# A change to a kernel

A Trainium2 kernel in raw Bass. Each change is traced through the code before it is run; then its result is given, and at the end why.

## The inputs

From the reference program:

~~~python
D_MODEL = 1024
BATCH = 1
SEQ = 256
DEPTH = 1
EPS = 1e-6
HG_HEADS = 8
HG_KDIM = 128
HG_VDIM = 128
HG_CHUNK = 64
HG_WIDTH_K = HG_HEADS * HG_KDIM
HG_WIDTH_V = HG_HEADS * HG_VDIM
MLA_HEADS = 8
MLA_Q_RANK = 384
MLA_KV_RANK = 256
MLA_NOPE = 128
MLA_ROPE = 64
MLA_VDIM = 128
MLA_QK_DIM = MLA_NOPE + MLA_ROPE
ROPE_THETA = 10000.0
Q_BLOCK = 128
N_BRANCH = 2
IN_SPLITS = (HG_WIDTH_K, HG_WIDTH_K, HG_WIDTH_V, HG_WIDTH_V, MLA_Q_RANK, MLA_KV_RANK, MLA_ROPE, D_MODEL, D_MODEL)
IN_COLS = sum(IN_SPLITS)
N_GROUPS = 8
EXPERTS_PER_GROUP = 8
N_EXPERTS = N_GROUPS * EXPERTS_PER_GROUP
TOP_K_IN_GROUP = 2
EXPERT_FF = 512
MOE_BLOCK = 128
HEAD_DIM = 64
MOBA_HEADS = 8
MOBA_BLOCK = 256
MOBA_TOPK = 3
MOBA_Q_CHUNK = 8
DSA_HEADS = 8
DSA_TOPK = 256
DSA_Q_CHUNK = 16
IDX_HEADS = 8
IDX_DIM = 64
MEM_LEN = 256
X_HEADS = 4
X_HEAD_DIM = 128
RMS_EPS = 1e-6
N_BRANCH_2 = 3
MOBA_W = MOBA_HEADS * HEAD_DIM
DSA_W = DSA_HEADS * HEAD_DIM
X_W = X_HEADS * X_HEAD_DIM
NEG_INF = -jnp.inf
def setup_inputs(seed=0):
    out = dict(first_inputs(seed))
    for name, value in second_inputs(seed + 1).items():
        if name != "x":
            out[name + "_2"] = value
    return out
def setup_inputs(seed=0):
    import zlib
    import numpy as np
    out = dict(_drawn_inputs(seed))
    spreads = {}
    factors = {'hg_out_norm_w': 3.606,
     'mla_q_norm_w': 8.0,
     'mla_kv_norm_w': 6.854,
     'router_group_b': 3.869,
     'router_expert_b': 8.0,
     'g_in_2': 5.936,
     'b_merge_2': 8.0,
     'g_mem_2': 8.0}
    for name, (base, spread) in spreads.items():
        noise = np.random.default_rng([zlib.crc32(name.encode()), seed]).standard_normal(out[name].shape)
        drawn = base * np.exp(spread * noise) if base else spread * noise
        out[name] = __import__('jax').numpy.asarray(drawn.astype(out[name].dtype))
    for name, factor in factors.items():
        out[name] = (out[name] * factor).astype(out[name].dtype)
    return out
~~~

## The kernel

This version passes the check below. Parts that the changes do not touch are left out, as marked.

~~~python
from contextlib import ExitStack
import numpy as np
import concourse.bass as bass
from concourse import mybir
F32 = mybir.dt.float32
F32R = mybir.dt.float32r
I32 = mybir.dt.int32
U32 = mybir.dt.uint32
ALU = mybir.AluOpType
ACT = mybir.ActivationFunctionType
AX = mybir.AxisListType
P = 128
S = 256
NT = S // P
D = 1024
KC = D // P
EPS = 1e-6
NEG = -1e30
USED = -3e38
SLOTS = 4
SLOT = 4096
HH = 8
XH = 4
HG_SCALE = 128 ** -0.5
MLA_Q, MLA_KV, MLA_ROPE = 384, 256, 64
MLA_SCALE = 192 ** -0.5
NG, NE_G, FF = 8, 8, 512
NEXP = NG * NE_G
CAP = 32
EG = 4
GROUPS = NEXP // EG
SEL = 128
TOPK = 64
LEVELS = [1, 2, 4, 8, 16, 32, 64]
C_ID, C_EPS, C_VEC, C_CAUS, C_LEV = 0, 128, 136, 336, 464
C_TRI = C_LEV + 128 * (len(LEVELS) + 1)
C_ONE, C_IOTA, C_IOTA8, C_INVF, C_COS, C_SIN, C_REV8 = (C_TRI + x for x in (128, 256, 288, 296, 328, 392, 456))
NCONST = C_REV8 + 8
# ... lines 39 to 55 left out
    half = 32
# ... lines 57 to 77 left out
def units_2():
    u = [("iq", 4096), ("ikw", 4608), ("dq", 2048), ("dv", 3072), ("dk", 2560), ("mv", 1024), ("mq", 0),
         ("dg", 3584), ("mk", 512), ("mg", 1536)]
    u = [(n, "w_in_2", c, 72 if n == "ikw" else 512, 8) for n, c in u]
    u += [("xq", "w_in_2", 4680, 512, 8), ("xg", "w_in_2", 5192, 512, 8)]
    u += [(f"gl{i}", "w_in_2", 5704 + 512 * i, 512, 8) for i in range(6)]
    u += [("um", "w_up_moba_2", 0, 1024, 4), ("ud", "w_up_dsa_2", 0, 1024, 4), ("ux", "w_up_cross_2", 0, 1024, 4)]
    u += [(f"w2{i}", "w_out_2", 512 * i, 512, 8) for i in range(2)]
    return u
UNITS_1, UNITS_2 = units_1(), units_2()
UNITS_MEM = [("xk", "w_mem_kv_2", 0, 512, 8), ("xva", "w_mem_kv_2", 512, 256, 8), ("xvb", "w_mem_kv_2", 768, 256, 8)]
CAUSAL = [(0, 0, 8, 1), (1, 0, 4, 2), (1, 4, 4, 2)]
CROSS = [(0, 0, 4, 2), (1, 0, 4, 2)]
CHUNKS = [("mla", c) for c in CAUSAL] + [("dsa", c) for c in CAUSAL] + [("moba", c) for c in CAUSAL] + \
         [("cross", c) for c in CROSS]
def slots(kind, nh):
    return list(range(nh)) if kind == "cross" else [*range(0, nh, 2), *range(1, nh, 2)]
def level_blocks(n):
    if n < 6:
        return [(32 * j, 32 * j, 32) for j in range(4)]
    if n == 6:
        return [(64 * j, 64 * j + 32, 32) for j in range(2)]
    return [(32 * j, 64, 64) for j in range(2)]
def in_pairs(kind, nh):
    at = list(enumerate(slots(kind, nh)))
    return at if kind == "cross" else [at[i + n] for i in range(nh // 2) for n in (0, nh // 2)]
def index_at(i, nk):
    return i % 2, (i // 2) * nk
def plan():
    p = []
    def proj(*names):
        p.extend(("proj", n, "P") for n in names)
    def soft(g):
        p.extend([("scores", g, "A"), ("soft", g, "")])
# ... lines 112 to 219 left out
PLAN = plan()
USE, FULL_AT = {}, {}
def count_uses():
    n = dict.fromkeys(("P0", "P1", "A", "B"), 0)
    turn = 0
    for name, arg, regions in PLAN:
        use = {}
        for r in regions:
            if r == "P":
                r, turn = f"P{turn}", 1 - turn
            n[r] += 1
            use[r] = n[r]
        USE[name, arg] = use
count_uses()
SEQ = {g: n for n, g in enumerate(arg for name, arg, _ in PLAN if name == "scores")}
AT = {n: g for g, n in SEQ.items()}
STEP_UNIT = {f"uq{i}{c}": f"uq{i}" for i in range(2) for c in "np"}
STEP_UNIT |= {n: "ukv" for n in ("kn0", "kn1", "vm0", "vm1")}
STEP_UNIT |= {f"u{c}{i}": f"u{c}" for c in "mdx" for i in range(2)}
LAST = {"uq0": "uq0p", "uq1": "uq1p", "ukv": "vm1", "um": "um1", "ud": "ud1", "ux": "ux1"}
CHUNKS_G = [("w1", 0), ("w1", 1), ("w3", 0), ("w3", 1), ("w2", 0), ("w2", 1)]
NC_G = len(CHUNKS_G)
PAIRS = GROUPS // 2
def build(nc, ins, out):
    with ExitStack() as ctx:
        def sb(name, shape, dt=F32):
            return ctx.enter_context(nc.sbuf_tensor(name, shape, dt))
        def sem(name):
            return ctx.enter_context(nc.semaphore(name))
        ring = sb("ring", [P, SLOTS, SLOT])
        X = sb("X", [P, NT, D])
        consts = sb("consts_sb", [P, NCONST])
        arena = sb("arena", [P, 14 * 2048])
        small = sb("small", [P, 512])
# ... lines 254 to 261 left out
        def area(a, *shape, off=0):
            n = int(np.prod(shape))
            ap = arena[:, a * 2048 + off:a * 2048 + off + n]
            if len(shape) == 1:
                return ap
            names = "abcd"[:len(shape)]
            kw = {names[i]: shape[i] for i in range(len(shape))}
            return ap.rearrange(f"p ({' '.join(names)}) -> p {' '.join(names)}", **kw)
# ... lines 270 to 273 left out
        GA, GB, GH = area(9, KC, S), area(10, KC, S), area(11, NT, D)
        C = area(13, NT, 704)
# ... lines 276 to 295 left out
        L = area(12, NT, 72)
        lrow = area(12, NT, 8, off=256)
        PAD = NEXP + EG
# ... lines 299 to 303 left out
        xm, xo = area(0, NT, D), area(5, NT, D)
        xT_mid, junk, junk2 = area(10, KC, S), area(12, NT, D), area(2, NT, D)
# ... lines 306 to 321 left out
        gl = [area(0, KC, S), area(1, KC, S), area(2, KC, S)]
        wrow, wrow_f = consts[:, C_LEV:C_TRI], area(8, D, off=1024)
        ps = {"P0": ctx.enter_context(nc.psum_tensor("psP0", [P, 1024], F32)),
              "P1": ctx.enter_context(nc.psum_tensor("psP1", [P, 1024], F32)),
              "A": ctx.enter_context(nc.psum_tensor("psA", [P, 1024], F32)),
              "B": ctx.enter_context(nc.psum_tensor("psB", [P, 1024], F32))}
# ... lines 328 to 330 left out
        full = {r: sem(f"full_{r}") for r in ps}
# ... lines 332 to 361 left out
        sel_ready, pos_step = sem("sel_ready"), sem("pos_step")
        selW_ready, selT_full, selT_copied = sem("selW_ready"), sem("selT_full"), sem("selT_copied")
        gathered, xs_ready = sem("gathered"), sem("xs_ready")
        gate_read, hid_ready, turned, hidT_ready = sem("gate_read"), sem("hid_ready"), sem("turned"), sem("hidT_ready")
        no_rows = sem("no_rows")
        y_copied, scattered, added = sem("y_copied"), sem("scattered"), sem("added")
        o_summed, index_added = sem("o_summed"), sem("index_added")
        weighed, mid_squares, mid_roots = sem("weighed"), sem("mid_squares"), sem("mid_roots")
        mid_ready = sem("mid_ready")
        ONE_UP = {"act": (gate_read, selT_copied, y_copied), "dve": (hid_ready, pos_step)}
        def one_up(e, name):
            for s in ONE_UP[name]:
                e.sem_inc(s, 1)
        stored = sem("stored")
        w2_tile, x_done, x_squared, x_rooted, x_out = (sem(n) for n in ("w2_tile", "x_done", "x_squared", "x_rooted", "x_out"))
        final_sums = sem("final_sums")
        block = ctx.enter_context(nc.Block())
        def wait_full(e, key, region=None):
            for r, n in USE[key].items():
                if region in (None, r):
                    e.wait_ge(full[r], n)
        def wait_empty(e, key, region=None):
            for r, n in USE[key].items():
                if region in (None, r):
                    e.wait_ge(empty[r], n)
        def region_of(key):
            return list(USE[key])[0]
        def may_fill(e, key, region=None):
            for r, n in USE[key].items():
                if region in (None, r) and n > 1:
                    e.wait_ge(empty[r], n - 1)
        def bc(ap, shape, axis):
            return ap.unsqueeze(axis).broadcast_to(shape)
        unit_at = {}
        for lands, units in ((landed, UNITS_1), (landed2, UNITS_2)):
            for n, u in enumerate(units):
                unit_at[u[0]] = (n % SLOTS, lands[n % SLOTS], 16 * (n // SLOTS + 1), u)
        def unit_ap(name):
            slot, _, _, (_, _, _, cols, kc) = unit_at[name]
            return ring[:, slot, 0:kc * cols].rearrange("p (k n) -> p k n", k=kc)
        def wait_unit(e, name):
            e.wait_ge(unit_at[name][1], unit_at[name][2])
        def chunk_stats(g):
            base = 64 + 24 * (SEQ[g] % 2)
            return [small[:, base + 8 * i:base + 8 * i + CHUNKS[g][1][2]] for i in range(3)]
        def chunk_of(c):
            return held[c % 4], chunk_in[c % 4]
        SCATTER = [(0, 0, 0), (0, 1, 512), (1, 0, 0), (1, 1, 512)]
# ... lines 410 to 412 left out
            def gather():
                for k in range(KC):
                    for t in range(NT):
                        mm = pe.matmul(zA[:, k * P:(k + 1) * P], xnf[:, t, k * P:(k + 1) * P],
                                       selA[:, t].rearrange("p j c -> p (j c)"), start=(t == 0), stop=(t == NT - 1))
                    if k % 4 == 3:
                        mm.then_inc(gathered, 1)
            def wait_chunk(pair, c):
                pe.wait_ge(chunk_in[c % 4], pair * 48 + 16 * (c // 4 + 1))
            def up(pair, c, z, x, half):
                wait_chunk(pair, c)
                for k in range(4):
                    for j in range(EG):
                        mm = pe.matmul(z[j * CAP:(j + 1) * CAP, :], x[:, 4 * half + k, j * CAP:(j + 1) * CAP],
                                       held[c % 4][:, k // 2, j, (k % 2) * 512:(k % 2 + 1) * 512],
                                       start=(half == 0 and k == 0), stop=(half == 1 and k == 3))
                mm.then_inc(used, 1)
# ... lines 430 to 444 left out
            def scatter(parts):
                for n in parts:
                    t, half, c = SCATTER[n]
                    pe.matmul(zA[:, c:c + 512], selTs[:, t * P:(t + 1) * P],
                              ysb[:, half * 512:(half + 1) * 512], start=True, stop=True).then_inc(scattered, 1)
# ... lines 450 to 457 left out
            def memory_keys(o):
                pe.wait_ge(xk_copied, o) if o else pe.wait_ge(xk_in, 16)
                for k in range(KC):
                    mm = pe.matmul(ps["B"][:, 768:1024], wxk[:, k, o * P:(o + 1) * P], memT[:, k, :],
                                   start=(k == 0), stop=(k == KC - 1))
                mm.then_inc(xk_made, 1)
            def memory_values(t):
                pe.wait_ge(xv_copied, t) if t else pe.wait_ge(xvb_in, 16)
                for k in range(KC):
                    mm = pe.matmul(ps["B"][:, 768:1024], memT[:, k, t * P:(t + 1) * P], wxvb[:, k],
                                   start=(k == 0), stop=(k == KC - 1))
                mm.then_inc(xv_made, 1)
# ... lines 470 to 522 left out
            def scatter_last(n):
                t, half, _ = SCATTER[n]
                pe.wait_ge(y_copied, last * 2 + half)
                pe.matmul(ps["AB"[t]][:, half * 512:half * 512 + 512], selTs[:, t * P:(t + 1) * P],
                          ysb[:, half * 512:(half + 1) * 512], start=True, stop=True).then_inc(scattered, 1)
            def turn_rows(n):
                t, half, _ = SCATTER[n]
                pe.wait_ge(added, last * 4 + (n + 1))
                for i in range(4 * half, 4 * half + 4):
                    tr = pe.transpose(ps["AB"[t]][:, i * P:(i + 1) * P], X[:, t, i * P:(i + 1) * P], ident)
                tr.then_inc(full["AB"[t]] if half else raw_half, 1)
# ... lines 534 to 546 left out
            def keys_copy(o):
                act.wait_ge(xk_made, o + 1)
                act.activation(xkT[:, o, :], ps["B"][:, 768:1024], ACT.Copy).then_inc(xk_copied, 1)
            def values_copy(t):
                act.wait_ge(xv_made, t + 1)
                act.activation(xvb[:, t, :], ps["B"][:, 768:1024], ACT.Copy).then_inc(xv_copied, 1)
# ... lines 553 to 589 left out
            def first_of(row, top, one):
                link(dve.tensor_reduce(top, row, AX.X, ALU.max))
                for t in range(NT):
                    x = dve.scalar_tensor_tensor(out=place[:, t, :], in0=row[:, t, :], scalar=top[:, t:t + 1], in1=rev8,
                                                 op0=ALU.is_equal, op1=ALU.mult)
                link(x)
                link(dve.tensor_reduce(first, place, AX.X, ALU.max))
                link(tt(one, rev2, bc(first, [P, NT, 8], 2), ALU.is_equal))
# ... lines 598 to 638 left out
        def select(dve, tt, columns):
            iota = consts[:, C_IOTA:C_IOTA + CAP].unsqueeze(1).unsqueeze(1).broadcast_to([P, NT, EG, CAP])
            p4 = pos[:, :, columns].unsqueeze(3).broadcast_to([P, NT, EG, CAP])
            tt(selA, iota, p4, ALU.is_equal).then_inc(sel_ready, 1)
# ... lines 643 to 646 left out
            def rows(it, x):
                for h in range(2):
                    dve.wait_ge(gathered, it * 2 + (h + 1))
                    tt(x[:, 4 * h:4 * h + 4, :], ps["A"][:, 512 * h:512 * h + 512].rearrange("p (k n) -> p k n", k=4),
                       bc(vec[:, V_FFN + 4 * h:V_FFN + 4 * h + 4], [P, 4, SEL], 2), ALU.mult).then_inc(xs_ready, 1)
            def add(it, *parts):
                for n in parts:
                    t, half, c = SCATTER[n]
                    dve.wait_ge(scattered, it * 4 + (n + 1))
                    dst = X[:, t, half * 512:(half + 1) * 512]
                    tt(dst, dst, ps["A"][:, c:c + 512], ALU.add).then_inc(added, 1)
# ... lines 658 to 680 left out
            def add_last(n):
                t, half, _ = SCATTER[n]
                dve.wait_ge(scattered, last * 4 + (n + 1))
                dst = X[:, t, half * 512:(half + 1) * 512]
                tt(dst, dst, ps["AB"[t]][:, half * 512:half * 512 + 512], ALU.add).then_inc(added, 1)
            def rows_copy(t):
                r = "AB"[t]
                wait_full(dve, ("norm", "mid"), r)
                tt(xT_mid[:, 4:KC, t * P:(t + 1) * P], ps[r][:, 512:1024].rearrange("p (k n) -> p k n", k=4),
                   bc(vec[:, V_MID + 4:V_MID + KC], [P, 4, P], 2), ALU.mult).then_inc(empty[r], 1)
# ... lines 691 to 701 left out
        def _(sp):
# ... lines 703 to 710 left out
            def load(units, n):
                name, tensor, c0, cols, kc = units[n]
                if n >= SLOTS:
                    prev = units[n - SLOTS][0]
                    key = ("proj", LAST.get(prev, prev))
                    r = region_of(key)
                    sp.wait_ge(full[r], USE[key][r])
                slot, land, _, _ = unit_at[name]
                dst = ring[:, slot, 0:kc * cols].rearrange("p (k n) -> p k n", k=kc)
                src = ins[f"u_{name}"].rearrange("p (k n) -> p k n", k=kc)
                sp.dma_start(dst, src).then_inc(land, 16)
# ... lines 722 to 731 left out
            sp.dma_start(wxk, ins["u_xk"].rearrange("p (k n) -> p k n", k=KC)).then_inc(xk_in, 16)
            wait_full(sp, ("scores", 2))
            sp.dma_start(wxvb, ins["u_xvb"].rearrange("p (k n) -> p k n", k=KC)).then_inc(xvb_in, 16)
            wait_full(sp, ("proj", "wb1"))
# ... lines 736 to 754 left out
            with sp.Fori(1, PAIRS) as q:
                pair_loads(0, q, False)
            sp.wait_ge(rounds_ready, 1)
            rounds = sp.value_load(ints[0:1, 2:3], min_val=0, max_val=S // CAP - 1) + 1
            with sp.If(rounds > 1):
                with sp.Fori(1, rounds) as r:
                    with sp.Fori(0, PAIRS) as q:
                        pair_loads(r, q, False)
            for n in range(len(UNITS_2)):
                if n < SLOTS:
                    sp.wait_ge(used, rounds * (GROUPS * NC_G) - (2 if n < 2 else 1))
                if UNITS_2[n][0] == "um":
                    sp.wait_ge(index_added, 6)
                    sp.dma_start(wrow_f, ins["g_final_2"].unsqueeze(0).broadcast_to([P, D])).then_inc(row_in, 16)
                load(UNITS_2, n)
            for n, (t, half) in enumerate(((0, 0), (0, 1), (1, 0), (1, 1))):
                part = slice(512 * half, 512 * half + 512)
                sp.wait_ge(x_out, n + 1)
                sp.dma_start(out[0, t * P:(t + 1) * P, part], xo[:, t, part]).then_inc(stored, 16)
            sp.wait_ge(stored, 64)
        @block.gpsimd
        def _(pool):
            pool.wait_ge(rounds_ready, 1)
            wait_full(pool, ("proj", "xva"))
            pool.memset(selTs, 0.0)
            pool.memset(ysb, 0.0).then_inc(no_rows, 1)
        @block.tensor
        def _(pe):
            def transposes(key, src_of, region, n, done=True):
                may_fill(pe, key, region)
                for i in range(n):
                    mm = pe.transpose(ps[region][:, i * P:(i + 1) * P], src_of(i), ident)
                mm.then_inc(full[region], 1)
            begun = {}
            def proj(key, name, lhs_of, rhs_of, kc, outs):
# ... lines 790 to 800 left out
                if stop_at == len(dsts) * kc:
                    mm.then_inc(full[r], 1)
            def rows_out(cols):
                return lambda z: [z[:, t * 512:t * 512 + cols] for t in range(NT)]
            def feats_out(z):
                return [z[:, c * S:(c + 1) * S] for c in range(4)]
            def feature_major(key, name, src, kc=8, c0=0, stride=P):
                w = unit_ap(STEP_UNIT.get(name, name))
                proj(key, name, lambda o, k: w[:, k, c0 + o * stride:c0 + o * stride + P],
                     lambda o, k: src[:, k, :], kc, feats_out)
            def token_major(key, name, src, kc=8, w=None, cols=512):
                w = unit_ap(name) if w is None else w
                proj(key, name, lambda o, k: src[:, k, o * P:(o + 1) * P],
                     lambda o, k: w[:, k], kc, rows_out(cols))
# ... lines 815 to 818 left out
            for name, arg, _ in PLAN:
# ... lines 820 to 829 left out
                elif name == "root_row":
# ... lines 831 to 834 left out
                    for t in range(NT):
                        mm = pe.matmul(ps[r][:, t * P:(t + 1) * P], row_of, diag[:, t, :], start=True, stop=True)
                    mm.then_inc(full[r], 1)
                elif name == "xT":
                    pass
                elif name == "proj" and arg == "wo1":
# ... lines 841 to 849 left out
                    for k in range(KC):
                        mm = pe.matmul(z[:, 512:1024], Y[:, k, P:S], w[:, k], start=(k == 0), stop=(k == KC - 1))
                        if k == 3:
                            pe.wait_ge(x_sum, 1)
                            may_fill(pe, ("xT", 1), "A")
                            for i in range(4, KC):
                                tr = pe.transpose(ps["A"][:, i * P:(i + 1) * P], X[:, 0, i * P:(i + 1) * P], ident)
                            tr.then_inc(full["A"], 1)
                    mm.then_inc(full[region_of(key)], 1)
                elif name == "proj" and arg == "rt":
# ... lines 860 to 862 left out
                    def logits(t):
                        for k in range(KC):
                            mm = pe.matmul(z[:, t * 512:t * 512 + 72], hT[:, k, t * P:(t + 1) * P], rtw[:, k],
                                           start=(k == 0), stop=(k == KC - 1))
                        return mm
# ... lines 868 to 872 left out
                    for i in range(4, KC):
                        tr = pe.transpose(ps["B"][:, i * P:(i + 1) * P], X[:, 1, i * P:(i + 1) * P], ident)
                    tr.then_inc(full["B"], 1)
                    wait_empty(pe, ("xT", 2))
                    logits(1).then_inc(full[region_of(key)], 1)
                elif name == "proj":
                    unit = STEP_UNIT.get(arg, arg)
# ... lines 880 to 887 left out
                        def columns_of(o, k):
                            if o == 0:
                                pe.wait_ge(xT_scaled, k + 1)
                            return xT_raw[:, k, :]
# ... lines 892 to 921 left out
                    elif arg == "wo0":
                        wait_empty(pe, ("proj", "wb1" if upto is None else "wb0"))
                        token_major(key, arg, Y)
                    elif arg in ("iq", "dq", "dk", "dv", "mq", "mk", "mv"):
                        if arg == "iq" and upto:
                            pe.wait_ge(raw_copied, upto // 8 + upto // 12)
                            wait_empty(pe, ("norm", "mid"), "A" if upto == 8 else "B")
                        if arg == "dq":
                            wait_empty(pe, ("root_row", "mid"))
                        token_major(key, arg, xT_mid if arg == "iq" else hT)
                    elif arg == "ikw":
                        token_major(key, arg, xT_mid, cols=72)
                    elif arg in ("xq", "mg", "dg", "xg") or arg[:2] == "gl":
                        feature_major(key, arg, hT)
                    elif arg == "xva":
                        wait_empty(pe, ("norm", "mem"))
                        token_major(key, arg, memT, w=wxva, cols=256)
                    elif arg[0] == "u":
                        kind = {"m": "mg", "d": "dg", "x": "xg"}[arg[1]]
                        last = {"m": 8, "d": 5, "x": 10}[arg[1]]
                        if arg[2] == "0":
                            wait_empty(pe, ("pv", last))
                        feature_major(key, arg, sg[kind], kc=4, c0=512 * int(arg[2]))
                    elif arg in ("w20", "w21"):
                        wait_empty(pe, ("proj", "ux0" if upto == 4 else "ux1"))
                        token_major(key, arg, gl[0])
                elif name == "level":
                    n = arg
                    if n:
                        pe.wait_ge(hg_ready, n + 1)
                    else:
                        pe.wait_ge(hg_ready, 1)
                    q, k = (lq, lk) if n else (hq, hk)
                    if n <= len(LEVELS):
                        for t, r in enumerate("AB"):
                            may_fill(pe, key, r)
                            for h in range(HH):
                                for row, col, width in level_blocks(n):
                                    mm = pe.matmul(ps[r][row:row + 32, h * P + col:h * P + col + width],
                                                   k[:, h, t * P + row:t * P + row + 32],
                                                   q[:, h, t * P + col:t * P + col + width], start=True, stop=True)
                            mm.then_inc(full[r], 1)
                    else:
                        may_fill(pe, key)
                        for h in range(HH):
                            mm = pe.matmul(ps["A"][:, h * P:(h + 1) * P], k[:, h, 0:P], q[:, h, P:S],
                                           start=True, stop=True)
                        mm.then_inc(full["A"], 1)
                elif name == "cnorm":
                    pe.wait_ge(normed, 2)
                    for t, r in enumerate("AB"):
                        transposes(key, lambda i, t=t: C[:, t, i * P:(i + 1) * P], r, 5)
                elif name == "hg_out":
# ... lines 975 to 978 left out
                    for t, r in enumerate("AB"):
                        may_fill(pe, key, r)
                        for h in range(HH):
# ... lines 982 to 984 left out
                            mm = pe.matmul(dst, hattn[:, t, h, :], hv[:, t, h * P:(h + 1) * P], start=(t == 0), stop=True)
                        mm.then_inc(full[r], 1)
                elif name == "hg_outT":
                    pe.wait_ge(o_done, 1)
                    for t, r in enumerate("AB"):
                        transposes(key, lambda i, t=t: hgo[:, t, i * P:(i + 1) * P], r, 8)
                elif name == "qkpT":
                    pe.wait_ge(roped, 3)
                    for t, r in enumerate("AB"):
                        may_fill(pe, key, r)
                        for i in range(4):
                            pe.transpose(ps[r][:, i * P:(i + 1) * P], qpe[:, t, i * P:(i + 1) * P], ident)
                        pe.transpose(ps[r][:, 4 * P:5 * P], kpe2[:, t, :], ident).then_inc(full[r], 1)
                elif name == "ropeT":
                    pe.wait_ge(roped, {"iq": 4, "ik": 5, "dq": 6, "dk": 7, "mq": 8, "mk": 9}[arg])
# ... lines 1000 to 1004 left out
                elif name == "index":
# ... lines 1006 to 1011 left out
                    for i in range(nh):
# ... lines 1013 to 1016 left out
                        mm = pe.matmul(ps[r][:, at:at + nk], qkT["iq"][lo:lo + 64, h // 2, t * P:(t + 1) * P],
                                       ikT[lo:lo + 64, 0:nk], start=True, stop=True)
                    mm.then_inc(full[r], 1)
                elif name == "scores":
                    kind, (t, h0, nh, nb) = CHUNKS[arg]
# ... lines 1022 to 1097 left out
        def _(act):
            n_seq = [0]
            def link(i):
                n_seq[0] += 1
                i.then_inc(act_seq, 1)
                act.wait_ge(act_seq, n_seq[0])
            act.dma_start(ints[:, 0:2], ins["places"][:, :]).then_inc(pos_in, 16)
            def square_sums(src, junk, n, col, width):
                for t in range(NT):
                    i = act.activation(junk(t), src(t), ACT.Square, accum_out=small[:, col + t:col + t + 1])
                    if t == NT - 1:
                        link(i)
                act.activation(small[:, col + 2:col + 4], small[:, col:col + 2], ACT.Sqrt, bias=eps,
                               scale=1.0 / width).then_inc(roots, 1)
            def evac_copy(key, dst, region=None, view=None, func=ACT.Copy, **kw):
                r = region or region_of(key)
                act.wait_ge(full[r], USE[key][r])
                act.activation(dst, view(ps[r]), func, **kw).then_inc(empty[r], 1)
            four = lambda z: z[:, :].rearrange("p (c n) -> p c n", c=4)
            rows = lambda z: z[:, :].rearrange("p (t n) -> p t n", t=2)
            for name, arg, _ in PLAN:
# ... lines 1119 to 1224 left out
                elif name == "cnorm":
# ... lines 1226 to 1232 left out
                    act.activation(small[:, 44:46], small[:, 40:42], ACT.Sqrt, bias=eps, scale=1.0 / MLA_Q)
                    act.activation(small[:, 46:48], small[:, 42:44], ACT.Sqrt, bias=eps, scale=1.0 / MLA_KV).then_inc(roots, 1)
                    act.wait_ge(angles, 1)
                    act.activation(rope1[:, :, 0:32], rope1[:, :, 32:64], ACT.Sin).then_inc(sines, 1)
                elif name == "hg_out":
                    for t, r in enumerate("AB"):
                        act.wait_ge(full[r], USE[key][r])
                        act.activation(hgsq[:, t, :], ps[r][:, :], ACT.Square).then_inc(o_sq, 1)
                    act.wait_ge(o_summed, 1)
                    act.activation(small[:, 144:160], small[:, 128:144], ACT.Sqrt, bias=eps, scale=1.0 / P).then_inc(roots, 1)
                elif name == "qkpT":
                    for t, r in enumerate("AB"):
                        act.wait_ge(full[r], USE[key][r])
                        link(act.activation(qpeT[:, :, t * P:(t + 1) * P],
                                            ps[r][:, 0:512].rearrange("p (c n) -> p c n", c=4), ACT.Copy))
                        act.activation(kpeT[:, t * P:(t + 1) * P], ps[r][:, 512:640], ACT.Copy).then_inc(empty[r], 1)
                elif name == "ropeT":
                    for t, r in enumerate("AB"):
                        act.wait_ge(full[r], USE[key][r])
                        if arg == "ik":
                            act.activation(ikT[:, t * P:(t + 1) * P], ps[r][:, 0:P], ACT.Copy).then_inc(empty[r], 1)
                        else:
                            act.activation(qkT[arg][:, :, t * P:(t + 1) * P],
                                           ps[r][:, 0:512].rearrange("p (c n) -> p c n", c=4), ACT.Copy).then_inc(empty[r], 1)
                elif name == "index":
                    if arg >= 2:
# ... lines 1259 to 1281 left out
                        x = act.activation(xnf[:, t, :], X[:, t, :], ACT.Copy, scale=small[:, 10 + t:11 + t])
                    x.then_inc(tokens_ready, 1)
                    act.wait_ge(rt_max, 1)
                    for t in range(NT):
                        x = act.activation(lrow[:, t, :], L[:, t, 0:8], ACT.Exp, bias=small[:, 206 + t:207 + t],
                                           accum_out=small[:, 210 + t:211 + t])
                    x.then_inc(rt_exp, 1)
                    act.wait_ge(rt_max2, 1)
                    act.activation(small[:, 218:220], small[:, 216:218], ACT.Exp).then_inc(rt_exp2, 1)
                elif name == "moe":
                    rounds = moe_scalar(act)
                elif name == "final":
                    t = arg
                    if t == 0:
                        act.activation(small[:, 236:237], eps, ACT.Sqrt)
                    for half in range(2):
                        act.wait_ge(x_done, 2 * t + half + 1)
                        x = act.activation(xo[:, t, 512 * half:512 * half + 512], X[:, t, 512 * half:512 * half + 512], ACT.Square,
                                           accum_out=small[:, 48 + 2 * t + half:49 + 2 * t + half])
                    x.then_inc(x_squared, 1)
                    act.wait_ge(final_sums, t + 1)
                    act.activation(small[:, 54 + t:55 + t], small[:, 52 + t:53 + t], ACT.Sqrt, bias=eps, scale=1.0 / D).then_inc(x_rooted, 1)
        @block.vector
        def _(dve):
            n_seq = [0]
            def link(i):
                n_seq[0] += 1
                i.then_inc(dve_seq, 1)
                dve.wait_ge(dve_seq, n_seq[0])
            def tt(o, a, b, op):
                return dve.tensor_tensor(o, a, b, op)
            n_roots = [0]
            def inverse_root(col, n=2):
                n_roots[0] += 1
                dve.wait_ge(roots, n_roots[0])
                link(dve.reciprocal(small[:, col:col + n], small[:, col:col + n]))
            four = lambda z: z[:, :].rearrange("p (c n) -> p c n", c=4)
            rows = lambda z: z[:, :].rearrange("p (t n) -> p t n", t=2)
            def into_T(key, dst, wcol):
                for t, r in enumerate("AB"):
                    dve.wait_ge(full[r], USE[key][r])
                    tt(dst[:, :, t * P:(t + 1) * P], ps[r][:, :].rearrange("p (k n) -> p k n", k=KC),
                       bc(vec[:, wcol:wcol + KC], [P, KC, P], 2), ALU.mult).then_inc(empty[r], 1)
# ... lines 1325 to 1350 left out
            def blocks(ap, b):
                return ap.rearrange("p h (n b) -> p (h n) b", b=2 * b)
            n_roped = [0]
            def signal_roped(i):
                n_roped[0] += 1
                i.then_inc(roped, 1)
                dve.wait_ge(roped, n_roped[0])
            for name, arg, _ in PLAN:
# ... lines 1359 to 1448 left out
                elif name == "proj":
# ... lines 1450 to 1476 left out
                        signal_roped(x)
                    elif arg in ("wa0", "wa1"):
                        i = int(arg[2])
                        wait_full(dve, key)
                        tt(Y[:, 4 * i:4 * i + 4, :], four(ps[r]), GA[:, 4 * i:4 * i + 4, :], ALU.mult).then_inc(empty[r], 1)
                    elif arg in ("wb0", "wb1"):
                        i = int(arg[2])
                        wait_full(dve, key)
                        link(tt(GB[:, 4 * i:4 * i + 4, :], four(ps[r]), GB[:, 4 * i:4 * i + 4, :], ALU.mult))
                        tt(Y[:, 4 * i:4 * i + 4, :], Y[:, 4 * i:4 * i + 4, :], GB[:, 4 * i:4 * i + 4, :], ALU.add).then_inc(empty[r], 1)
                    elif arg == "wo1":
                        dve.wait_ge(wo_half, 1)
                        tt(X[:, 0, 512:D], ps[r][:, 0:512], X[:, 0, 512:D], ALU.add).then_inc(x_sum, 1)
                        wait_full(dve, key)
                        tt(X[:, 1, 512:D], ps[r][:, 512:1024], X[:, 1, 512:D], ALU.add).then_inc(empty[r], 1)
                    elif arg in ("w20", "w21"):
                        i = int(arg[2])
                        wait_full(dve, key)
                        part = X[:, 1, 512 * i:512 * i + 512]
                        tt(part, ps[r][:, 512:1024], part, ALU.add).then_inc(x_done, 1)
                    elif arg in ("wo0",):
                        i = int(arg[2])
                        wait_full(dve, key)
                        x = tt(X[:, :, 512 * i:512 * i + 512], rows(ps[r]), X[:, :, 512 * i:512 * i + 512], ALU.add)
                        x.then_inc(empty[r], 1)
                    elif arg == "rt":
                        wait_full(dve, key)
                        for t in range(NT):
                            x = dve.scalar_tensor_tensor(out=L[:, t, :], in0=ps[r][:, t * 512:t * 512 + 72], scalar=small[:, 10 + t:11 + t],
                                                         in1=rbias, op0=ALU.mult, op1=ALU.add)
                        x.then_inc(empty[r], 1)
                        wait_empty(dve, key)
                    elif arg == "ikw":
                        wait_full(dve, key)
                        z = rows(ps[r])
                        for t in range(NT):
# ... lines 1513 to 1522 left out
                    elif arg[0] == "u" and arg[1] in "mdx":
# ... lines 1524 to 1527 left out
                        if g == 0:
                            for n in (0, 1):
                                wait_empty(dve, ("proj", f"gl{n}"))
                            tt(gl[0][:, part, :], four(ps[r]), gl[0][:, part, :], ALU.mult).then_inc(empty[r], 1)
                        else:
                            wait_empty(dve, ("proj", f"gl{2 * g + i}"))
                            link(tt(gl[g][:, part, :], four(ps[r]), gl[g][:, part, :], ALU.mult))
                            tt(gl[0][:, part, :], gl[0][:, part, :], gl[g][:, part, :], ALU.add).then_inc(empty[r], 1)
                elif name == "level":
                    n = arg
                    if n == 0:
                        link(dve.memset(hattn[:, :, :, :], 0.0))
                    if n <= len(LEVELS):
                        mask = bc(consts[:, C_LEV + P * n:C_LEV + P * (n + 1)].bitcast(I32), [P, HH, P], 1)
                        for t, r in enumerate("AB"):
                            dve.wait_ge(full[r], USE[key][r])
                            dve.copy_predicated(hattn[:, t, :, :], mask,
                                                ps[r][:, :].rearrange("p (h n) -> p h n", h=HH)).then_inc(empty[r], 1)
                    else:
                        wait_full(dve, key)
                        dve.tensor_copy(hattn[:, 2, :, :], ps["A"][:, :].rearrange("p (h n) -> p h n", h=HH)).then_inc(empty["A"], 1)
# ... lines 1549 to 1562 left out
                elif name == "cnorm":
# ... lines 1564 to 1568 left out
                    for t, r in enumerate("AB"):
                        dve.wait_ge(full[r], USE[key][r])
                        tt(cT[:, :, t * P:(t + 1) * P], ps[r][:, 0:640].rearrange("p (k n) -> p k n", k=5),
                           bc(vec[:, V_QN:V_QN + 5], [P, 5, P], 2), ALU.mult).then_inc(empty[r], 1)
# ... lines 1573 to 1623 left out
                elif name == "soft":
# ... lines 1625 to 1632 left out
                    if SEQ[g] >= 2:
                        wait_full(dve, ("probsT", AT[SEQ[g] - 2]))
                    wait_full(dve, ("scores", g))
                    if g == 0:
                        wait_full(dve, ("hg_out", 0))
# ... lines 1638 to 1647 left out
                    x.then_inc(empty["A"], 1)
                    dve.wait_ge(empty["A"], USE["scores", g]["A"])
                    link(dve.tensor_reduce(rsum, s3, AX.X, ALU.max))
                    dve.tensor_scalar(nmax, rsum, -1.0, None, ALU.mult).then_inc(sm_max, 1)
# ... lines 1652 to 1660 left out
                elif name == "pv":
# ... lines 1662 to 1673 left out
                    else:
# ... lines 1675 to 1677 left out
                        tt(gate[:, c0:c0 + n, tsl], ps["B"][:, 0:n * P].rearrange("p (h n) -> p h n", h=n),
                           gate[:, c0:c0 + n, tsl], ALU.mult).then_inc(empty["B"], 1)
                elif name == "xT":
                    if arg == 0:
                        dve.wait_ge(rt_in, 32)
                        tt(rtw, rtw, bc(vec[:, V_FFN:V_FFN + KC], [P, KC, 72], 2), ALU.mult).then_inc(rt_scaled, 1)
                    elif arg == 2:
# ... lines 1685 to 1689 left out
                        dve.wait_ge(roots, n_roots[0])
                        dve.reciprocal(small[:, 10:12], small[:, 10:12]).then_inc(ffn_sums, 1)
                        dve.wait_ge(ffn_sums, 2)
                elif name == "rank":
                    route(dve, link, tt)
                elif name == "moe":
                    rounds = experts(dve, link, tt)
                elif name == "final":
                    t = arg
                    if t == 0:
                        for i in range(2):
                            dve.wait_ge(w2_tile, i + 1)
                            part = X[:, 0, 512 * i:512 * i + 512]
                            tt(part, ps[region_of(("proj", f"w2{i}"))][:, 0:512], part, ALU.add).then_inc(x_done, 1)
                        dve.wait_ge(row_in, 32)
                    dve.wait_ge(x_squared, t + 1)
                    tt(small[:, 52 + t:53 + t], small[:, 48 + 2 * t:49 + 2 * t], small[:, 49 + 2 * t:50 + 2 * t], ALU.add).then_inc(final_sums, 1)
                    dve.wait_ge(x_rooted, t + 1)
                    link(dve.reciprocal(small[:, 56 + t:57 + t], small[:, 54 + t:55 + t]))
                    for half in range(2):
                        part = slice(512 * half, 512 * half + 512)
                        dve.scalar_tensor_tensor(out=xo[:, t, part], in0=X[:, t, part], scalar=small[:, 56 + t:57 + t],
                                                 in1=wrow_f[:, part], op0=ALU.mult, op1=ALU.mult).then_inc(x_out, 1)
_AS_THEY_ARE = ["x", "mem_2", "router_group_w", "router_expert_w", "final_norm_w", "g_final_2"]
def laid_out(inputs):
    given = {name: np.ascontiguousarray(inputs[name]) for name in _AS_THEY_ARE}
    for name, tensor, c0, cols, kc in UNITS_1 + UNITS_2 + UNITS_MEM:
        if tensor != "router":
            w = np.asarray(inputs[tensor])[0][:, c0:c0 + cols]
            given[f"u_{name}"] = np.ascontiguousarray(w.reshape(kc, P, cols).transpose(1, 0, 2)).reshape(P, kc * cols)
    columns = np.zeros((P, 200), np.float32)
    def put(at, v, k):
        columns[:, at:at + k] = np.asarray(v).reshape(k, P).T
    put(V_ATT, inputs["attn_norm_w"][0], 8)
    put(V_FFN, inputs["ffn_norm_w"][0], 8)
# ... lines 1725 to 1741 left out
    for c, (which, half) in enumerate(CHUNKS_G):
# ... lines 1743 to 1748 left out
def kernel(**inputs):
    import concourse.bacc as bacc
    from concourse.bass_utils import run_bass_kernel_spmd
    nc = bacc.Bacc("TRN2", target_bir_lowering=False, num_devices=1, dynamic_dma_scratch_size=512)
    arrays, ins = {}, {}
    for name, a in laid_out(inputs).items():
        arrays[f"in_{name}"] = a
        ins[name] = nc.dram_tensor(f"in_{name}", a.shape, mybir.dt.from_np(a.dtype), kind="ExternalInput").ap()
    out = nc.dram_tensor("out_0", (1, S, D), F32, kind="ExternalOutput").ap()
    build(nc, ins, out)
    r = run_bass_kernel_spmd(nc, [arrays], core_ids=[0])
    return r.results[0]["out_0"]
~~~

## The check

Each version is built for the chip and then run in the instruction-level simulator with its race detector on. The run must end, and the outputs must be finite and agree with the reference within bounds. A version can fail by a data race, a semaphore race, a deadlock, NaN or inf, wrong values, a read of memory that it has not written, or a refusal by the build. The simulator fills memory that was never written with NaN and refuses most reads of bytes that still belong to an earlier tile.

## Change 1, to the kernel above

~~~diff
--- before.py
+++ after.py
@@ -374,6 +374,7 @@
                 e.sem_inc(s, 1)
         stored = sem("stored")
         w2_tile, x_done, x_squared, x_rooted, x_out = (sem(n) for n in ("w2_tile", "x_done", "x_squared", "x_rooted", "x_out"))
+        w2_part, x_weighed, x_inverse, x_scaled = (sem(n) for n in ("w2_part", "x_weighed", "x_inverse", "x_scaled"))
         final_sums = sem("final_sums")
         block = ctx.enter_context(nc.Block())
         def wait_full(e, key, region=None):
@@ -767,7 +768,7 @@
                     sp.wait_ge(index_added, 6)
                     sp.dma_start(wrow_f, ins["g_final_2"].unsqueeze(0).broadcast_to([P, D])).then_inc(row_in, 16)
                 load(UNITS_2, n)
-            for n, (t, half) in enumerate(((0, 0), (0, 1), (1, 0), (1, 1))):
+            for n, (t, half) in enumerate(((0, 0), (0, 1), (1, 1))):
                 part = slice(512 * half, 512 * half + 512)
                 sp.wait_ge(x_out, n + 1)
                 sp.dma_start(out[0, t * P:(t + 1) * P, part], xo[:, t, part]).then_inc(stored, 16)
@@ -944,7 +945,15 @@
                         feature_major(key, arg, sg[kind], kc=4, c0=512 * int(arg[2]))
                     elif arg in ("w20", "w21"):
                         wait_empty(pe, ("proj", "ux0" if upto == 4 else "ux1"))
-                        token_major(key, arg, gl[0])
+                        if arg == "w21" and upto is None:
+                            z, w = ps[region_of(key)], unit_ap(arg)
+                            for c in (0, 256):
+                                for k in range(KC):
+                                    mm = pe.matmul(z[:, 512 + c:768 + c], gl[0][:, k, P:S], w[:, k, c:c + 256],
+                                                   start=(k == 0), stop=(k == KC - 1))
+                                mm.then_inc(w2_part if c == 0 else full[region_of(key)], 1)
+                        else:
+                            token_major(key, arg, gl[0])
                 elif name == "level":
                     n = arg
                     if n:
@@ -1294,13 +1303,19 @@
                     t = arg
                     if t == 0:
                         act.activation(small[:, 236:237], eps, ACT.Sqrt)
-                    for half in range(2):
-                        act.wait_ge(x_done, 2 * t + half + 1)
-                        x = act.activation(xo[:, t, 512 * half:512 * half + 512], X[:, t, 512 * half:512 * half + 512], ACT.Square,
-                                           accum_out=small[:, 48 + 2 * t + half:49 + 2 * t + half])
+                    for n, (c0, c1) in enumerate(((0, 512), (512, D)) if t == 0 else ((0, 512), (512, 768), (768, D))):
+                        act.wait_ge(x_done, 2 * t + n + 1)
+                        x = act.activation((xo if t == 0 else junk2)[:, t, c0:c1], X[:, t, c0:c1], ACT.Square,
+                                           accum_out=small[:, 48 + 10 * t + n:49 + 10 * t + n])
                     x.then_inc(x_squared, 1)
                     act.wait_ge(final_sums, t + 1)
                     act.activation(small[:, 54 + t:55 + t], small[:, 52 + t:53 + t], ACT.Sqrt, bias=eps, scale=1.0 / D).then_inc(x_rooted, 1)
+                    if t == 1:
+                        act.wait_ge(x_weighed, 1)
+                        act.wait_ge(x_inverse, 2)
+                        act.activation(xo[:, 1, 0:512], xo[:, 1, 0:512], ACT.Copy, scale=small[:, 57:58]).then_inc(x_scaled, 1)
+                        act.wait_ge(x_scaled, 1)
+                        act.dma_start(out[0, P:S, 0:512], xo[:, 1, 0:512]).then_inc(stored, 16)
         @block.vector
         def _(dve):
             n_seq = [0]
@@ -1489,11 +1504,19 @@
                         tt(X[:, 0, 512:D], ps[r][:, 0:512], X[:, 0, 512:D], ALU.add).then_inc(x_sum, 1)
                         wait_full(dve, key)
                         tt(X[:, 1, 512:D], ps[r][:, 512:1024], X[:, 1, 512:D], ALU.add).then_inc(empty[r], 1)
-                    elif arg in ("w20", "w21"):
-                        i = int(arg[2])
+                    elif arg == "w20":
                         wait_full(dve, key)
-                        part = X[:, 1, 512 * i:512 * i + 512]
+                        r = region_of(key)
+                        part = X[:, 1, 0:512]
                         tt(part, ps[r][:, 512:1024], part, ALU.add).then_inc(x_done, 1)
+                        dve.wait_ge(x_done, 3)
+                        tt(xo[:, 1, 0:512], part, wrow_f[:, 0:512], ALU.mult).then_inc(x_weighed, 1)
+                    elif arg == "w21":
+                        r = region_of(key)
+                        for c in (0, 256):
+                            dve.wait_ge(w2_part, 1) if c == 0 else wait_full(dve, key)
+                            part = X[:, 1, 512 + c:768 + c]
+                            tt(part, ps[r][:, 512 + c:768 + c], part, ALU.add).then_inc(x_done, 1)
                     elif arg in ("wo0",):
                         i = int(arg[2])
                         wait_full(dve, key)
@@ -1703,10 +1726,12 @@
                             tt(part, ps[region_of(("proj", f"w2{i}"))][:, 0:512], part, ALU.add).then_inc(x_done, 1)
                         dve.wait_ge(row_in, 32)
                     dve.wait_ge(x_squared, t + 1)
-                    tt(small[:, 52 + t:53 + t], small[:, 48 + 2 * t:49 + 2 * t], small[:, 49 + 2 * t:50 + 2 * t], ALU.add).then_inc(final_sums, 1)
+                    n = 2 + t
+                    dve.tensor_reduce(small[:, 52 + t:53 + t], small[:, 48 + 10 * t:48 + 10 * t + n], AX.X, ALU.add).then_inc(final_sums, 1)
                     dve.wait_ge(x_rooted, t + 1)
-                    link(dve.reciprocal(small[:, 56 + t:57 + t], small[:, 54 + t:55 + t]))
-                    for half in range(2):
+                    dve.reciprocal(small[:, 56 + t:57 + t], small[:, 54 + t:55 + t]).then_inc(x_inverse, 1)
+                    dve.wait_ge(x_inverse, t + 1)
+                    for half in range(t, 2):
                         part = slice(512 * half, 512 * half + 512)
                         dve.scalar_tensor_tensor(out=xo[:, t, part], in0=X[:, t, part], scalar=small[:, 56 + t:57 + t],
                                                  in1=wrow_f[:, part], op0=ALU.mult, op1=ALU.mult).then_inc(x_out, 1)
~~~

### Trace

1. The hunks in order.
 - Four semaphores are added: w2_part, x_weighed, x_inverse, x_scaled.
 - SP: the output stores drop from four to three, leaving out (1,0).
 - PE: the last part of w21 (`upto is None`) becomes two 256-column groups into z[:, 512:768] and z[:, 768:1024]. The increments are w2_part, then full.
 - ACT final: tile 1 is squared in three pieces, with its junk output in junk2 and sums in small[:, 58:61]. ACT then scales xo[:, 1, 0:512] and stores it by DMA.
 - DVE w20: adds the product of X[:, 1, 0:512] and wrow_f, written to xo[:, 1, 0:512].
 - DVE w21: two adds of 256 columns, each raising x_done.
 - DVE final: a tensor_reduce replaces the two-column add, x_inverse replaces link, and tile 1 writes half 1 only.

2. Store counts. DVE final 0 runs `range(0, 2)` and raises x_out to 1 and 2. Final 1 runs `range(1, 2)` and raises it to 3. SP waits for 1, 2, 3 with (0,0), (0,1), (1,1), which match. `stored` gets 3 × 16 from SP and 16 from ACT, 64 in all, and the only wait is for 64. No partial set of increments can meet it, so two issuing engines do no harm.

3. Is x_done counted rightly? ACT waits for 1 and 2 before squaring X[:, 0], and those two increments stand in DVE's final 0. So final 0 precedes w20 on DVE, or the passing version would have squared the wrong tile. Then w20 gives 3 and w21 gives 4 and 5. ACT's tile 1 waits are 2+0+1=3, 4 and 5, for columns 0:512, 512:768 and 768:1024. The new `dve.wait_ge(x_done, 3)` follows its own third increment. The counts close.

4. Is wrow_f in place for the product in w20? `dve.wait_ge(row_in, 32)` stands in final 0, earlier on the same queue. The other input, X[:, 1, 0:512], is covered by the x_done wait between the two instructions. All operands are fp32 in SBUF and start at partition 0.

5. xo[:, 1, 0:512]. DVE writes it in w20. ACT no longer uses that tile as junk, since `(xo if t == 0 else junk2)` selects area 2. ACT's scaling waits for x_weighed 1 and x_inverse 2. small[:, 57] is the second reciprocal, 56+1. The scaling raises x_scaled, and the DMA is issued after `wait_ge(x_scaled, 1)`. DVE final 1 writes only columns 512:1024 of tile 1. Disjoint bytes and ordered reads.

6. junk2 as scratch. area(2) also carries gl[2]. The last printed reader is DVE's `tt(gl[0]..., gl[g]...)` in the ux steps. PE waits for the emptying of ux1 before the w2 work ends, w20's full follows, and x_done 3 follows that. ACT's first write to junk2 comes after x_done 3, so the old reader has finished.

7. Sums. For t=0 the columns are 48:50 with n=2; for t=1 they are 58, 59, 60 with n=3, and the reduce reads 58:61. Results go to 52 and 53, roots to 54 and 55, reciprocals to 56 and 57. chunk_stats starts at 64. No live column is overwritten. x_squared is raised on the last of three ACT instructions; ScalarE's queue is strict FIFO, and the passing pair already has that form. x_inverse goes 1 then 2, each waited on before use by DVE.

8. Does the new PE branch cover w21? It computes only `gl[0][:, k, P:S]`, tile 1. Tile 0 must come from an earlier partial issue, the one DVE's second w2_tile wait needs. The splitting lines in plan and proj are left out, so this point is not decided here. Within the branch, group c=0 takes k=0..7 with start at k=0 and stop at k=7, then raises w2_part. Group c=256 does the same into 768:1024 and raises full. Weight columns 0:256 and 256:512 match the destinations. The second `start=True` clears the bank's written bits, but the first group is complete and its data stays, so the values survive.

9. Which banks do the halves occupy? Each region is [P, 1024] fp32, 4 KiB per partition, two banks of 512 columns. Columns 512:768 and 768:1024 are both in the region's second bank, across all 128 partitions and so all four quadrants.

10. What orders DVE's read of 512:768 against PE's writes of 768:1024? PE issues matmul k=7 of c=0 with `.then_inc(w2_part, 1)` and goes straight on to k=0 of c=256, with no wait between. DVE does `dve.wait_ge(w2_part, 1)` and then `tt(part, ps[r][:, 512:768], part, ALU.add)`. That wait orders the read after the first group only. PE's next eight matmuls do not wait for the read, and the read does not wait for `full`. Both engines are released at the same moment: VectorE reads the bank while TensorE writes it.

11. Do disjoint columns save it? The Trainium skill's PSUM page says a TensorE write and a VectorE read in the same bank and 32-partition quadrant at once raise PSUM_COLLISION even at disjoint columns, and that protection must go by bank and quadrant, not address. All four quadrants are shared here. The older split in wo1 differs: DVE reads 0:512 while PE fills 512:1024, which are different banks.

12. Could DVE be late enough to miss the overlap? After w20 it has two 512-column operations, while PE runs eight matmuls of the first w21 group. Even if DVE arrived late, no semaphore would force its read after the second group. The second add, 768:1024, waits for full and meets no more writes.

13. Forecast. Counts, buffers and the tail handshakes hold. The fault is the unordered PE write and DVE read in the second bank of w21's region, present on every schedule as a missing order and likely as a real overlap. The remaining doubt is whether the checker judges PSUM by bank or by byte. By byte, the version would pass. The expected failure is a PSUM bank conflict.

Verdict before the run: it fails with a data race (chance of passing: 27 in 100).

### Result

The version failed with a data race.

~~~text
PsumBankConflict: PSUM bank conflict (core 0): DVE READ(psP1) and the earlier PE WRITE(psP1) both use PSUM bank 3, partitions 0-31, and nothing orders them: the earlier instruction is PE instruction #4101 and engine DVE is only synchronized with PE instructions through #4093.
Prior Instruction I-3913 :  PE Matmult out=[dt.float32@psP1_set+768:[[1024, 128], [1, 256]]] in=[dt.float32@ring_set+12032:[[16384, 128], [1, 256]], dt.float32@arena_set+1920:[[28672, 128], [1, 128]]] start_tensor_calc=False stop_tensor_calc=True tile_size=(128, 128) tile_position=(0, 0)  update:S[full_P1]++1
Current Instruction I-5343 : DVE TensorTensor wait:S[w2_part]>=1 out=[dt.float32@X_set+1536:[[2048, 128], [1, 256]]] in=[dt.float32@psP1_set+512:[[1024, 128], [1, 256]], dt.float32@X_set+1536:[[2048, 128], [1, 256]]] op=AluOpType.add  update:S[x_done]++1
~~~

## Trying a fix

Steps 9 and 10 found this: PE #4101 writes `psP1` from 768, DVE reads from 512, both in bank 3, and `w2_part` synchronizes only through #4093. Moving the second group to P1's first bank preserves the overlap; it needs final 0's tile-0 read finished, hence `x_done` 2.

~~~diff
--- before.py
+++ after.py
@@ -948,7 +948,9 @@
                         if arg == "w21" and upto is None:
                             z, w = ps[region_of(key)], unit_ap(arg)
-                            for c in (0, 256):
+                            for c, at in ((0, 512), (256, 0)):
+                                if c:
+                                    pe.wait_ge(x_done, 2)
                                 for k in range(KC):
-                                    mm = pe.matmul(z[:, 512 + c:768 + c], gl[0][:, k, P:S], w[:, k, c:c + 256],
+                                    mm = pe.matmul(z[:, at:at + 256], gl[0][:, k, P:S], w[:, k, c:c + 256],
                                                    start=(k == 0), stop=(k == KC - 1))
                                 mm.then_inc(w2_part if c == 0 else full[region_of(key)], 1)
@@ -1514,8 +1516,8 @@
                     elif arg == "w21":
                         r = region_of(key)
-                        for c in (0, 256):
+                        for c, at in ((0, 512), (256, 0)):
                             dve.wait_ge(w2_part, 1) if c == 0 else wait_full(dve, key)
                             part = X[:, 1, 512 + c:768 + c]
-                            tt(part, ps[r][:, 512 + c:768 + c], part, ALU.add).then_inc(x_done, 1)
+                            tt(part, ps[r][:, at:at + 256], part, ALU.add).then_inc(x_done, 1)
                     elif arg in ("wo0",):
                         i = int(arg[2])
~~~

DVE reads bank 3 while PE fills P1's first bank, and `full` guards the second read. `x_done` 2 ends the tile-0 read; later increments follow it on DVE. A deadlock would need `w2_tile` 2 to come after this wait; the message's synchronization through #4093 makes that unlikely. The left-out partial issue of w21 and a fault hidden in the changed tail are the remaining doubts. Chance of passing: 86 in 100.

The patched version passed the check.

The run confirms that the new order is free of races and deadlock in the simulator; the patched version was not run on a chip. The patch cures the fault: the first add can still overlap the second group, now from another bank. It gives up a little freedom, since PE's second group must wait for DVE's second tile-0 add. No run tested the changed tail's hunks alone.

## Why change 1 failed

A semaphore on the first group orders a reader after that group only, so PSUM must be guarded by bank and quadrant, not by column. The rule comes from the message and from the Trainium skill's PSUM page, which adds that colliding reads mostly return wrong data. Before the change, DVE read tile 1 only after `full`, with no later matmul of w21 left to write that bank. A chip would likely be harmed whenever the two overlap in time (not run).

The trace in hindsight. The forecast was right, by the right cause. Step 10 decided it, with steps 9 and 11 supplying bank and rule. The result settles step 13's doubt: the checker judges by bank, since columns 512:768 and 768:1024 share no byte. Step 8 left tile 0 to the omitted lines of plan and proj; in the patched version PE waits for both tile-0 adds before the second group, and it ended without deadlock, so both w2_tile increments came before that group. Step 3 placed final 0 before w20 by inference from the passing counts, because plan is not printed; the pass agrees with it.

To carry over. When a matmul output is split so that its first part can be read early, check that the parts lie in different PSUM banks (or quadrants), or that a wait orders the early read and the later writes; a semaphore on the first part does not order the reader against PE's later writes to the same bank.
